# A change to a kernel

A Trainium2 kernel in raw Bass for eight cores. Each change is traced through the code before it is run; then its result is given, and at the end why.

## The inputs

From the reference program:

~~~python
D_MODEL = 1024
BATCH = 1
SEQ = 512
DEPTH = 1
HEAD_DIM = 64
ROPE_THETA = 10000.0
EPS = 1e-6
SWA_Q_HEADS = 8
SWA_KV_HEADS = 2
SWA_WINDOW = 128
SWA_BLOCK = 128
MOBA_HEADS = 8
MOBA_BLOCK = 256
MOBA_TOPK = 3
MOBA_Q_CHUNK = 16
GLA_HEADS = 4
GLA_DK = 64
GLA_DV = 128
GLA_GATE_RANK = 16
GLA_TAU = 16.0
GLA_CHUNK = 64
N_BRANCH = 3
SWA_WIDTH = SWA_Q_HEADS * HEAD_DIM
MOBA_WIDTH = MOBA_HEADS * HEAD_DIM
GLA_WIDTH = GLA_HEADS * GLA_DV
D_FF = -(-8 * D_MODEL // (3 * 256)) * 256
IN_SIZES = (
    SWA_Q_HEADS * HEAD_DIM, SWA_KV_HEADS * HEAD_DIM, SWA_KV_HEADS * HEAD_DIM,
    MOBA_HEADS * HEAD_DIM, MOBA_HEADS * HEAD_DIM, MOBA_HEADS * HEAD_DIM,
    GLA_HEADS * GLA_DK, GLA_HEADS * GLA_DK, GLA_HEADS * GLA_DV,
    GLA_GATE_RANK, GLA_HEADS * GLA_DV,
    N_BRANCH * D_MODEL,
)
D_IN = sum(IN_SIZES)
kernel_name = "hybrid_swa_moba_gla_block"
_drawn_inputs = setup_inputs
def setup_inputs(seed: int = 0) -> dict:
    key = jax.random.key(seed)
    ks = jax.random.split(key, 24)
    f32 = jnp.float32
    nrm = lambda k, shape, scale: jax.random.normal(k, shape, f32) * scale
    gain = lambda k, shape: 1.0 + 0.05 * jax.random.normal(k, shape, f32)
    return {
        "x": nrm(ks[0], (BATCH, SEQ, D_MODEL), 1.0),
        "positions": jnp.broadcast_to(jnp.arange(SEQ, dtype=jnp.int32), (BATCH, SEQ)),
        "attn_norm": gain(ks[1], (DEPTH, D_MODEL)),
        "w_in": nrm(ks[2], (DEPTH, D_MODEL, D_IN), D_MODEL ** -0.5),
        "swa_q_norm": gain(ks[3], (DEPTH, HEAD_DIM)),
        "swa_k_norm": gain(ks[4], (DEPTH, HEAD_DIM)),
        "swa_sinks": nrm(ks[5], (DEPTH, SWA_Q_HEADS), 0.5),
        "moba_q_norm": gain(ks[6], (DEPTH, HEAD_DIM)),
        "moba_k_norm": gain(ks[7], (DEPTH, HEAD_DIM)),
        "gla_w_alpha": nrm(ks[8], (DEPTH, GLA_GATE_RANK, GLA_HEADS * GLA_DK), GLA_GATE_RANK ** -0.5),
        "gla_b_alpha": nrm(ks[9], (DEPTH, GLA_HEADS * GLA_DK), 0.1),
        "gla_out_norm": gain(ks[10], (DEPTH, GLA_DV)),
        "w_branch_swa": nrm(ks[11], (DEPTH, SWA_WIDTH, D_MODEL), SWA_WIDTH ** -0.5),
        "w_branch_moba": nrm(ks[12], (DEPTH, MOBA_WIDTH, D_MODEL), MOBA_WIDTH ** -0.5),
        "w_branch_gla": nrm(ks[13], (DEPTH, GLA_WIDTH, D_MODEL), GLA_WIDTH ** -0.5),
        "w_out": nrm(ks[14], (DEPTH, D_MODEL, D_MODEL), D_MODEL ** -0.5),
        "ffn_norm": gain(ks[15], (DEPTH, D_MODEL)),
        "w_ffn_gate": nrm(ks[16], (DEPTH, D_MODEL, D_FF), D_MODEL ** -0.5),
        "w_ffn_up": nrm(ks[17], (DEPTH, D_MODEL, D_FF), D_MODEL ** -0.5),
        "w_ffn_down": nrm(ks[18], (DEPTH, D_FF, D_MODEL), D_FF ** -0.5),
    }
def setup_inputs(seed=0):
    import zlib
    import numpy as np
    out = dict(_drawn_inputs(seed))
    spreads = {}
    factors = {'swa_q_norm': 8.0,
     'swa_k_norm': 8.0,
     'swa_sinks': 200.0,
     'moba_q_norm': 8.0,
     'moba_k_norm': 8.0,
     'gla_b_alpha': 3.664,
     'gla_out_norm': 2.91}
    for name, (base, spread) in spreads.items():
        noise = np.random.default_rng([zlib.crc32(name.encode()), seed]).standard_normal(out[name].shape)
        drawn = base * np.exp(spread * noise) if base else spread * noise
        out[name] = __import__('jax').numpy.asarray(drawn.astype(out[name].dtype))
    for name, factor in factors.items():
        out[name] = (out[name] * factor).astype(out[name].dtype)
    return out
~~~

## The kernel

This version passes the check below. Parts that the changes do not touch are left out, as marked.

~~~python
from contextlib import ExitStack
import numpy as np
import concourse.bass as bass
from concourse import mybir
F32 = mybir.dt.float32
F32R = mybir.dt.float32r
BF16 = mybir.dt.bfloat16
I32 = mybir.dt.int32
ALU = mybir.AluOpType
ACT = mybir.ActivationFunctionType
AX_X = mybir.AxisListType.X
NCORES = 8
P = 128
D = 1024
S = 512
OWN = S // NCORES
T = S // P
K = D // P
HD = 64
HEADS = 8
KV = 2
PAIRS = HEADS // 2
GH, GDK, GDV = 4, 64, 128
GK = GH * GDK
RANK = 16
F = 2816
FH = F // 2
FK = F // P
WIN = 2 * P
EPS = 1e-6
NEG = -1e30
PAST = S - OWN
C_QA, C_KA, C_VA, C_QB, C_KB, C_VB = 0, 512, 640, 768, 1280, 1792
C_QG, C_KG, C_VG, C_LOW, C_R, C_GATE = 2304, 2560, 2816, 3328, 3344, 3856
KGA_W = GK + RANK
PANELS = [("kga", K, KGA_W, 4, (1, 1, 1, 1, 2, 2)), ("kb", K, 512, 4, 4), ("q", K, 1024, 0, 2), ("gate0", K, 1024, 0, 2),
# ... lines 37 to 40 left out
FW = [512, 512, FH - 1024]
# ... lines 42 to 44 left out
CHUNK = 8192
SLOTS = 13
SCRATCH = 256
MORE_SLOTS = [("rope", ("gate1", 2)), ("keys_T", ("gate1", 4)), ("linear_values", ("gate2", 4)), ("decays", ("gate2", 4)),
              ("first_rests", ("vb", 0)), ("first_rows", ("vb", 0)), ("last_rests", ("vb", K - 1)),
              ("last_rows", ("vb", K - 1)), ("probabilities", ("br2", 2))]
MORE_SLOT = {}
ALL_SLOTS = SLOTS
# ... lines 53 to 55 left out
def pieces(kt, per):
    sizes = per if isinstance(per, tuple) else [min(per, kt - k) for k in range(0, kt, per)]
    first = [sum(sizes[:n]) for n in range(len(sizes))]
    return list(zip(first, sizes))
CHUNKS = []
AT = {}
STEP = {}
DONE = {}
CHUNK_STEP = []
_n = _off = 0
for _name, _kt, _w, _blocks, _per in PANELS:
    _starts = dict(pieces(_kt, _per))
    for _k in range(_kt):
        if _k in _starts:
# ... lines 70 to 72 left out
            _off += P * _cols
        AT[_name, _k] = (len(CHUNKS) - 1, (_k - _first) * _w)
        if _k == _kt - 1 and _blocks:
            for _t in range(_blocks):
                _n += 1
# ... lines 78 to 82 left out
STREAM = _off
KV_STEPS = [(name, k, w) for name, kt, w, blocks, _ in PANELS if blocks for k in range(kt)]
KV_AT = {(name, k): n for n, (name, k, w) in enumerate(KV_STEPS)}
HI_RING = 4
PLACE = []
AT_ONCE = -1
# ... lines 89 to 91 left out
for _i in range(len(CHUNKS)):
    if not _free:
        _free.append((PLACE[_freed][0], _freed))
        _free += [(MORE_SLOT[name], _freed) for name, past in MORE_SLOTS if AT[past][0] == _freed]
        _freed += 1
    _s, _dep = _free.pop(0)
    _uses[_s] += 1
    PLACE.append((_s, _uses[_s], _dep))
HEAD = 16
X_PIECES = [(0, 1), (1, 2), (2, 3), (3, 4), (4, 6), (6, 8)]
X_PIECE = {k: n for n, (a, b) in enumerate(X_PIECES) for k in range(a, b)}
WARM_UP = 8
COLS = [slice(0, 256), slice(256, 512)]
HALVES_ORDER = [0, 1, 4, 5, 2, 3, 6, 7]
SS_Q = T * HEADS
Q_FG, Q_GQ, Q_GKB, Q_GKA, Q_SINK, Q_GLAG, NS = 0, 8, 72, 136, 200, 204, 208
def build_layer(nc, x_head, x_T, x_own, small_in, weights, out):
    ctx = ExitStack()
    with ctx:
        def sem(name):
            return ctx.enter_context(nc.semaphore(name))
        R_RING = 384
        assert nc.sbuf_base <= R_RING, nc.sbuf_base
        R_H = R_RING + SLOTS * CHUNK
        R_WHI = R_H + 2 * K * S * 4
        R_ROPE = R_WHI + HI_RING * 2048
        R_LA = R_ROPE + 8192
        R_KB = R_LA + 8192
        R_VG = R_KB + T * 512 * 4
        R_REST = R_VG + T * 512 * 4
        assert K * S * 2 == CHUNK
        def at(name, shape, dt, offset):
            return nc.alloc_sbuf_tensor_at(name, shape, dt, offset=offset)
        R_VB = R_REST
        R_KGA = R_VB + T * 512 * 4
        R_KT = R_KGA + T * GK * 4
# ... lines 128 to 151 left out
        invf = at("invf", [P, HD // 2], F32, R_LA + 4096 + 2560)
        x_all = at("x_all", [P, HEAD + K * S], F32, R_KB - HEAD * 4)
        xT = x_all[:, HEAD:].rearrange("p (k s) -> p k s", k=K)
        gcol, posi, unseen = x_all[:, 0:K], x_all[:, K:K + T + 1].bitcast(I32), x_all[:, K + T + 1:K + T + 2]
        kb = at("kb", [P, T, HEADS, HD], F32, R_KB)
        vg = at("vg", [P, T, 512], F32, R_VG)
        off = [R_REST]
        def small(name, shape, dt=F32):
            n = 1
            for v in shape[1:]:
                n *= v
            t = at(name, shape, dt, off[0])
            off[0] += -(-n * (2 if dt == BF16 else 4) // 32) * 32
            return t
        vb = small("vb", [P, T, HEADS, HD])
        sq_a = at("sq_a", [P, K // 2, S], F32, R_VB)
        sq_b = at("sq_b", [P, K // 2, S], F32, R_KT)
        la_h = at("la_h", [P, T + 2, GK], F32R, R_VB)
        la_l = at("la_l", [P, T + 2, GK], F32R, R_KT)
        act_f = at("act_f", [P, FH], F32, R_VB)
        th = at("th", [P, 512], F32, R_VB + FH * 4)
        kga = small("kga", [P, T, GK])
        osb = at("osb", [P, 2, GDV], F32, R_KGA)
        osq = at("osq", [P, 2, GDV], F32, R_KGA + 1024)
        ybT = at("ybT", [P, PAIRS, OWN], F32, R_KGA + 1024)
        tg1 = at("tg1", [P, 512], F32, R_KGA + 2048)
        vgo = at("vgo", [OWN, 2, GDV], F32, R_KGA)
        st = at("st", [P, 2, GDV], F32, R_KGA + 1024)
        kT = small("kT", [P, PAIRS, S])
        x_ab = at("x_ab", [P, 512], F32, off[0])
        kva = small("kva", [P, 2, 2 * P])
        R_KAT = off[0]
        kaT = small("kaT", [P, WIN])
        yaT = at("yaT", [P, PAIRS, OWN], F32, R_KAT)
        R_QT = off[0]
        qT = small("qT", [P, PAIRS, P])
        raw_m = at("raw_m", [P, 4, P], F32, R_QT)
        mT = at("mT", [P, K, OWN], F32, R_QT)
        qf = small("qf", [P, 512])
        hO = small("hO", [P, K, OWN])
        qex = small("qex", [P, 2 * GDK])
        qd = small("qd", [P, 2 * GDK])
        decT = small("decT", [P, 4, OWN])
        am = small("am", [P, 2, OWN])
        ctri = small("ctri", [P, OWN])
        R_LOW = off[0]
# ... lines 198 to 201 left out
        R_CTK = off[0]
# ... lines 203 to 213 left out
        mask_w = small("mask_w", [P, WIN], BF16)
        ident = small("ident", [P, P])
        identb = small("identb", [P, P], BF16)
        after_m = small("after_m", [P, P], F32R)
# ... lines 218 to 226 left out
        ry = small("ry", [P, 48])
        ru = small("ru", [P, 48])
        rr = small("rr", [P, 9])
        mx = small("mx", [P, 8])
        den = small("den", [P, 8])
        esk = small("esk", [P, PAIRS])
        tg0 = small("tg0", [P, 512])
        tg = [tg0[:, :], tg1[:, :], tg2[:, :]]
        assert off[0] <= nc.sbuf_top, off[0]
        qn = qf[:, :].rearrange("p (h d) -> p h d", d=HD)
        PS = ctx.enter_context(nc.psum_tensor("PS", [P, 8, 512], F32))
        w_landed = [sem(f"w_landed{s}") for s in range(ALL_SLOTS)]
        xT_landed = [sem(f"xT_landed{n}") for n in range(len(X_PIECES))]
        small_landed = sem("small_landed")
        r_ready, r2_ready = sem("r_ready"), sem("r2_ready")
        own_landed = sem("own_landed")
        out_landed = [sem(f"out_landed{n}") for n in range(2)]
        pe_steps = sem("pe_steps")
        hi_done, lo_done = sem("hi_done"), sem("lo_done")
        act_seq, dve_seq, pool_seq = sem("act_seq"), sem("dve_seq"), sem("pool_seq")
        consts, freqs, ones_set = sem("consts"), sem("freqs"), sem("ones_set")
        x_squared, hT_hi, hT_lo, hO_ready = (sem(n) for n in ("x_squared", "hT_hi", "hT_lo", "hO_ready"))
        sq_added, x_sums = sem("sq_added"), sem("x_sums")
        ang_ready, sin_done, tables_done = sem("ang_ready"), sem("sin_done"), sem("tables_done")
        kga_out, low_T, low_out, z_done, z_read = (sem(n) for n in ("kga_out", "low_T", "low_out", "z_done", "z_read"))
        soft_done, la_ready, la_rounded, la_split = (sem(n) for n in ("soft_done", "la_ready", "la_rounded", "la_split"))
        sums_done, decay_done, qdecay_out = (sem(n) for n in ("sums_done", "decay_done", "qdecay_out"))
        kdec_ready, qdec_ready, dec_T, dec_out = (sem(n) for n in ("kdec_ready", "qdec_ready", "dec_T", "dec_out"))
        kb_out, q_out, kva_out = sem("kb_out"), sem("q_out"), sem("kva_out")
        kb_roped, q_roped, ka_roped = sem("kb_roped"), sem("q_roped"), sem("ka_roped")
        kT_T, kT_out, qT_T, qT_out, kaT_out = (
# ... lines 258 to 275 left out
        BANK = {"q": 0, "gate0": 1, "gate1": 0, "rqg": 4, "gate2": 0, "br0": 4, "br2": 3, "br1": 7, "out": 3,
                "fg0": 4, "fu0": 5, "fg1": 6, "fu1": 7, "fg2": 0, "fu2": 1, "down0": 4, "down1": 5}
        KV_BANK = {"kga": (0, 1, 2, 3), "kb": (4, 5, 6, 7), "kva": (0, 0), "vg": (6, 7, 1, 5), "vb": (6, 7, 1, 5)}
        PM_BANK = (6, 7, 1, 5)
        PMT_BANK = (3, 0, 2, 4)
        PW_BANK = (2, 3)
        T_BANK = (2, 0)
        BANK2 = {"br1": 5, "out": 6}
        def rows_of(i, h):
            half = h if i < 2 else 1 - h
            return slice(half * OWN, (half + 1) * OWN)
        def slot_of(name, k, c0, c1):
            chunk, first = AT[name, k]
            return ring[PLACE[chunk][0]][:, first + c0:first + c1]
        def lo_of(name, k, w):
            chunk, first = AT[name, k]
            return ring_lo[PLACE[chunk][0]][:, first:first + w]
        def landed(engine, name, k):
            chunk, first = AT[name, k]
            if first == 0:
                s, use, _ = PLACE[chunk]
                engine.wait_ge(w_landed[s], 16 * use)
        @block.sync
        def _(sp_):
            def load_xT(n):
                k0, k1 = X_PIECES[n]
                if n == 0:
                    sp_.dma_start(x_all[:, 0:HEAD + S], x_head).then_inc(xT_landed[n], 16)
                else:
                    src = bass.AP(x_T.tensor, (k0 - 1) * P * S, [[(k1 - k0) * S, P], [1, (k1 - k0) * S]])
                    sp_.dma_start(xT[:, k0:k1, :].rearrange("p k s -> p (k s)"), src).then_inc(xT_landed[n], 16)
            load_xT(0)
            for i, (first, cols) in enumerate(CHUNKS):
                s, use, dep = PLACE[i]
                if dep != AT_ONCE:
                    sp_.wait_ge(pe_steps, CHUNK_STEP[dep])
                if dep == AT["vb", 0][0] and PLACE[i - 1][2] != dep:
                    sp_.dma_start(x_ab[:, :], x_own).then_inc(own_landed, 16)
                src = bass.AP(weights.tensor, first, [[cols, P], [1, cols]])
                sp_.dma_start(ring[s][:, 0:cols], src).then_inc(w_landed[s], 16)
                if i + 1 < len(X_PIECES):
                    load_xT(i + 1)
                if i == AT["kb", 0][0]:
                    sp_.dma_start(smalls[:, :], small_in).then_inc(small_landed, 16)
            for n, c in enumerate(COLS):
                sp_.wait_ge(y_final, n + 1)
                sp_.dma_start(out[:, c], x_ab[:, c]).then_inc(out_landed[n], 16)
            for n in range(2):
                sp_.wait_ge(out_landed[n], 16)
        @block.gpsimd
        def _(pool):
            G = nc.gpsimd
            seq = [0]
            def link(ins):
                seq[0] += 1
                ins.then_inc(pool_seq, 1)
                pool.wait_ge(pool_seq, seq[0])
            def keep(tile, op, base, step, mult, fill):
                n = tile.shape[1]
                return G.affine_select(out=tile, in_=tile, compare_op=op, fill=fill, base=base,
                                       pattern=[[step, n]], channel_multiplier=mult)
            link(G.memset(ident[:, :], 0.0))
            G.iota(column[:, :], pattern=[[1, S]], base=0, channel_multiplier=0, allow_small_or_imprecise_dtypes=True)
            keep(ident[:, :], ALU.not_equal, 0, -1, 1, 1.0).then_inc(consts, 1)
            after, own, past = raw_m[:, 0, :], raw_m[:, 1, :], raw_m[:, 3, :]
            G.memset(raw_m[:, 0:3, :], 1.0)
            G.memset(ctri[:, :], 1.0)
# ... lines 343 to 345 left out
            keep(after, ALU.is_gt, 0, -1, 1, 0.0)
            keep(own[:, 0:OWN], ALU.is_gt, 0, -1, 1, 0.0)
            keep(own[:, OWN:P], ALU.is_ge, OWN, 1, -1, 0.0)
            for d in (0, OWN, -OWN):
                link(keep(fold[:, :], ALU.not_equal, d, -1, 1, 1.0))
            link(G.memset(past[0:OWN, :], 1.0))
            link(G.memset(own[OWN:P, 0:OWN], 0.0))
            link(G.memset(own[0:OWN, OWN:P], 0.0))
            for h in range(2):
                link(keep(ctri[h * OWN:(h + 1) * OWN, :], ALU.is_ge, 0, 1, -1, 0.0))
            link(G.tensor_copy(identb[:, :], ident[:, :]))
            for n, m in enumerate((after_m, own_m, ones_r, past_m)):
                G.tensor_copy(m[:, :], raw_m[:, n, :])
            G.tensor_copy(cmask[:, :], ctri[:, :]).then_inc(consts, 1)
            pool.wait_ge(consts, 2)
            pool.wait_ge(xT_landed[0], 16)
            link(G.tensor_scalar(kmask[:, :], column[:, :], unseen, NEG, ALU.is_lt, ALU.mult))
            for h in range(2):
                rows = slice(h * OWN, (h + 1) * OWN)
                link(keep(kmask[rows, PAST:S], ALU.is_ge, 0, -1, 1, NEG))
            link(G.tensor_copy(mask_m[:, :], kmask[:, :]))
            for h in range(2):
                rows = slice(h * OWN, (h + 1) * OWN)
                link(keep(kmask[rows, S - WIN:S], ALU.is_gt, S - WIN - PAST + P, 1, -1, NEG))
            G.tensor_copy(mask_w[:, :], kmask[:, S - WIN:S]).then_inc(consts, 1)
        @block.scalar
        def _(act):
            A = nc.scalar.activation
            seq = [0]
            def link(ins):
                seq[0] += 1
                ins.then_inc(act_seq, 1)
                act.wait_ge(act_seq, seq[0])
            def round_hi(ns):
                for n in ns:
                    name, k, w = KV_STEPS[n]
                    landed(act, name, k)
                    if n >= HI_RING:
                        act.wait_ge(pe_steps, STEP[KV_STEPS[n - HI_RING][:2]])
                    A(whi[n % HI_RING][:, 0:w], slot_of(name, k, 0, w), ACT.Copy).then_inc(hi_done, 1)
            def steps(name):
                return range(KV_AT[name, 0], KV_AT[name, 0] + K)
            act.wait_ge(ones_set, 1)
            A(rr[:, 7:8], ones[:, 0:1], ACT.Copy)
            for k in range(K):
                act.wait_ge(xT_landed[X_PIECE[k]], 16)
                A(hT_h[:, k, :], xT[:, k, :], ACT.Copy, scale=gcol[:, k:k + 1]).then_inc(hT_hi, 1)
                round_hi(steps("kga")[k:k + 1])
            for k in range(K):
                if k % 2 == 0:
                    round_hi(steps("kb")[k // 2:k // 2 + 1])
                sq = sq_a[:, k, :] if k < K // 2 else sq_b[:, k - K // 2, :]
                A(sq, xT[:, k, :], ACT.Square).then_inc(x_squared, 1)
            act.wait_ge(ang_ready, 1)
            A(ang[:, 0:2, :, :], ang[:, 0:2, :, :], ACT.Sin).then_inc(sin_done, 1)
            round_hi(steps("kb")[K // 2:])
            act.wait_ge(r_ready, 1)
            act.wait_ge(hO_ready, 1)
            for t in range(T):
                act.wait_ge(pe_steps, DONE["kb", t])
                A(kb[:, t, :, :], PS[:, KV_BANK["kb"][t], :].rearrange("p (h d) -> p h d", d=HD), ACT.Copy,
                  scale=rr[:, t:t + 1])
                A(kb_sq[:, t, :], PS[:, KV_BANK["kb"][t], :], ACT.Square, scale=rr[:, t:t + 1]).then_inc(kb_out, 1)
            round_hi(steps("kva")[:4])
            act.wait_ge(pe_steps, DONE["q", 0])
            A(qf[:, :], PS[:, 0, :], ACT.Copy, scale=rr[:, 4:5]).then_inc(q_out, 1)
            act.wait_ge(z_read, 1)
            last = A(sp[:, :, :], PS[:, 4:8, 0:GK], ACT.Abs)
            link(last)
            link(A(sp[:, :, :], sp[:, :, :], ACT.Exp, scale=-1.0))
            A(sp[:, :, :], sp[:, :, :], ACT.Ln, bias=1.0).then_inc(soft_done, 1)
            round_hi(steps("kva")[4:])
            act.wait_ge(la_ready, 1)
            A(la_h[:, :, :], la[:, :, :], ACT.Copy).then_inc(la_rounded, 1)
            def gate(b):
                act.wait_ge(pe_steps, DONE[f"gate{b}", 0])
                A(tg[b], PS[:, BANK[f"gate{b}"], :], ACT.Tanh, scale=rr[:, 5:6]).then_inc(gate_out, 1)
            gate(0)
            act.wait_ge(pe_steps, DONE["kva", 1])
            for t in range(2):
                A(kva[:, t, :], PS[:, 0, t * 2 * P:(t + 1) * 2 * P], ACT.Copy,
                  scale=rr[:, T - 2 + t:T - 1 + t]).then_inc(kva_out, 1)
            round_hi(steps("vg")[:4])
# ... lines 429 to 438 left out
            for i in range(PAIRS):
                act.wait_ge(kT_T, i + 1)
                A(kT[:, i, :], PS[:, 2 + i % 2, :], ACT.Copy).then_inc(kT_out, 1)
            act.wait_ge(qT_T, 1)
            A(qT[:, :, :], PS[:, 0, :].rearrange("p (i n) -> p i n", i=PAIRS), ACT.Copy).then_inc(qT_out, 1)
            for t in range(T):
                act.wait_ge(pe_steps, DONE["vg", t])
                A(vg[:, t, :], PS[:, KV_BANK["vg"][t], :], ACT.Copy, scale=rr[:, t:t + 1]).then_inc(vg_out, 1)
            act.wait_ge(kdec_ready, 1)
            act.wait_ge(vg_out, T)
            A(vgo[:, :, :], vg[OWN:P, T - 1, :].rearrange("p (i e v) -> p i e v", e=2, v=GDV)[:, :, 0, :],
              ACT.Copy).then_inc(vgo_out, 1)
            round_hi(steps("vb")[:4])
            for n, i in enumerate((0, 2, 1, 3)):
                act.wait_ge(m_max, n + 1)
# ... lines 454 to 464 left out
            A(pwT[:, 0:2, :, :], PS[:, PW_BANK[0], :].rearrange("p (i t n) -> p i t n", i=2, t=2),
              ACT.Copy).then_inc(pw_out, 1)
            act.wait_ge(y_done, 1)
            A(yaT[:, :, :], PS[:, 4, 0:PAIRS * OWN].rearrange("p (i n) -> p i n", i=PAIRS),
              ACT.Copy).then_inc(y_out, 1)
            act.wait_ge(o_done, 1)
            for t, f in ((osb, ACT.Copy), (osq, ACT.Square)):
# ... lines 472 to 474 left out
            round_hi(steps("vb")[4:6])
# ... lines 476 to 479 left out
            round_hi(steps("vb")[6:])
            for i in (0, 2):
                act.wait_ge(pm_T, i + 1)
                A(pmT[:, i, :, :], PS[:, PMT_BANK[i], :].rearrange("p (t n) -> p t n", t=T), ACT.Copy).then_inc(pm_out, 1)
            for t in range(T):
                act.wait_ge(pe_steps, DONE["vb", t])
                A(vb[:, t, :, :], PS[:, KV_BANK["vb"][t], :].rearrange("p (h d) -> p h d", d=HD), ACT.Copy,
                  scale=rr[:, t:t + 1]).then_inc(vb_out, 1)
            for n in range(2):
                act.wait_ge(m_T, n + 1)
                rows = PS[:, T_BANK[n], 0:4 * OWN].rearrange("p (k h n) -> p k h n", h=2, n=OWN)
                for half in range(2):
                    k = 4 * half + 2 * n
                    A(mT[:, k:k + 2, :], rows[:, :, half, :], ACT.Copy, scale=0.5).then_inc(m_out, 1)
            act.wait_ge(x2_ready, 2)
            A(th[:, :], x_ab[:, :], ACT.Square, accum_out=ss[:, 0:1]).then_inc(x2_sq, 1)
            act.wait_ge(r2_ready, 1)
            for g in range(3):
# ... lines 498 to 502 left out
        def _(dve):
            V = nc.vector
            seq = [0]
            def link(ins):
                seq[0] += 1
                ins.then_inc(dve_seq, 1)
                dve.wait_ge(dve_seq, seq[0])
            FACTOR = 64 / 9
            def mean_square(rows, a, n, scale):
                link(V.tensor_scalar(rv[rows, a:n], ss[rows, a:n], FACTOR * scale, FACTOR * EPS, ALU.mult, ALU.add))
            def rsqrt(rows, a, n):
                v, y, u = rv[rows, a:n], ry[rows, a:n], ru[rows, a:n]
                link(V.tensor_scalar(y.bitcast(I32), v.bitcast(I32), 1, None, ALU.logical_shift_right))
                link(V.tensor_scalar(y.bitcast(I32), y.bitcast(I32), -1.0, float(0x5F3759DF), ALU.mult, ALU.add))
                link(V.tensor_tensor(u, y, y, ALU.mult))
                link(V.scalar_tensor_tensor(u, u, -0.5, v, ALU.mult, ALU.mult))
                link(V.scalar_tensor_tensor(y, u, 1.5, y, ALU.add, ALU.mult))
                link(V.tensor_tensor(u, y, y, ALU.mult))
                link(V.tensor_tensor(u, u, v, ALU.mult))
                link(V.scalar_tensor_tensor(u, u, -10 / 3, u, ALU.add, ALU.mult))
                link(V.scalar_tensor_tensor(y, u, 5.0, y, ALU.add, ALU.mult))
# ... lines 524 to 530 left out
            def split_lo(ns):
                for n in ns:
                    name, k, w = KV_STEPS[n]
                    dve.wait_ge(hi_done, n + 1)
                    V.tensor_tensor(lo_of(name, k, w), slot_of(name, k, 0, w), whi[n % HI_RING][:, 0:w].bitcast(F32),
                                    ALU.subtract).then_inc(lo_done, 1)
            def steps(name):
                return range(KV_AT[name, 0], KV_AT[name, 0] + K)
# ... lines 539 to 581 left out
            def rope(xs, a, b, ct, st_, n, heads, done, at_=0):
                full = [P, n, heads, HD]
                rs = ry[:, at_:at_ + n * heads].rearrange("p (t h) -> p t h", t=n).unsqueeze(3).to_broadcast(full)
                link(V.tensor_tensor(xs, xs, rs, ALU.mult))
                V.tensor_tensor(a, xs, ct.unsqueeze(2).to_broadcast(full), ALU.mult)
                link(V.tensor_tensor(b, xs, st_.unsqueeze(2).to_broadcast(full), ALU.mult))
                V.tensor_tensor(xs[:, :, :, 0:half], a[:, :, :, 0:half], b[:, :, :, half:HD], ALU.add)
                V.tensor_tensor(xs[:, :, :, half:HD], a[:, :, :, half:HD], b[:, :, :, 0:half],
                                ALU.add).then_inc(done, 1)
# ... lines 591 to 623 left out
            split_lo(steps("kva")[:4])
            dve.wait_ge(consts, 3)
            dve.wait_ge(z_done, 1)
            V.tensor_scalar(la[:, 0:T, :], PS[:, 4:8, 0:GK], 0.0, None, ALU.min).then_inc(z_read, 1)
# ... lines 628 to 638 left out
            split_lo(steps("kva")[4:])
            dve.wait_ge(la_rounded, 1)
            V.tensor_tensor(la_l[:, :, :], la[:, :, :], la_h[:, :, :].bitcast(F32), ALU.subtract).then_inc(la_split, 1)
            def rope_keys(n):
                t0 = 2 * n
                rope(kb[:, t0:t0 + 2, :, :], ropa[:, :, :, :], ropb[:, :, :, :], ctk[:, t0:t0 + 2, :],
                     stk[:, t0:t0 + 2, :], 2, HEADS, kb_roped, HEADS * t0)
                dve.wait_ge(kb_roped, n + 1)
# ... lines 647 to 695 left out
            V.tensor_copy(pwT[:, 2:4, :, :],
                          PS[:, PW_BANK[1], :].rearrange("p (i t n) -> p i t n", i=2, t=2)).then_inc(pw_out, 1)
            split_lo(steps("vb")[:4])
            dve.wait_ge(o_out, 1)
            link(V.reduce_sum(ss[:, 0:2], osq[:, :, :], AX_X))
# ... lines 701 to 707 left out
            V.scalar_tensor_tensor(qf[:, :], tg[0], 1.0, PS[:, BANK["br0"], :], ALU.add, ALU.mult).then_inc(br0_read, 1)
            split_lo(steps("vb")[4:])
            for i in (1, 3):
                dve.wait_ge(pm_T, i + 1)
# ... lines 712 to 715 left out
                          .rearrange("p (i n) -> p i n", i=PAIRS)).then_inc(y_out, 1)
            dve.wait_ge(gate_out, 3)
            dve.wait_ge(br0_read, 1)
            dve.wait_ge(pe_steps, DONE["br2", 0])
            link(V.scalar_tensor_tensor(mrg[:, :], tg[2], 1.0, PS[:, BANK["br2"], :], ALU.add, ALU.mult))
            link(V.tensor_tensor(mrg[:, :], mrg[:, :], qf[:, :], ALU.add))
            def half_whole(name, n):
                if n == 0:
                    dve.wait_ge(half_done[name], 1)
                    return PS[:, BANK[name], 0:256]
                dve.wait_ge(pe_steps, DONE[name, 0])
                return PS[:, BANK2[name], 0:256]
            for n, c in enumerate(COLS):
                link(V.scalar_tensor_tensor(qf[:, c], tg[1][:, c], 1.0, half_whole("br1", n), ALU.add, ALU.mult))
                V.tensor_tensor(mrg[:, c], mrg[:, c], qf[:, c], ALU.add).then_inc(merged, 1)
            dve.wait_ge(own_landed, 16)
            dve.wait_ge(m_T, 2)
            for n, c in enumerate(COLS):
                V.tensor_tensor(x_ab[:, c], x_ab[:, c], half_whole("out", n), ALU.add).then_inc(x2_ready, 1)
                dve.wait_ge(h2_T, n + 1)
                rows = PS[:, T_BANK[n], 0:4 * OWN].rearrange("p (k h n) -> p k h n", h=2, n=OWN)
                for half in range(2):
                    k = 4 * half + 2 * n
                    V.tensor_tensor(hO[:, k:k + 2, :], rows[:, :, half, :],
                                    sm[:, Q_FG + k:Q_FG + k + 2].unsqueeze(2).to_broadcast([P, 2, OWN]),
                                    ALU.mult).then_inc(h2_out, 1)
            dve.wait_ge(x2_sum, 1)
            link(V.tensor_scalar(rv[:, 0:1], PS[:, 1, 0:1], FACTOR / D, FACTOR * EPS, ALU.mult, ALU.add))
            rsqrt(every, 0, 1)
            V.tensor_scalar(rr[:, 7:8], ry[:, 0:1], 0.5, None, ALU.mult)
            V.scalar_tensor_tensor(rr[:, 8:9], ry[:, 0:1], 0.5, ry[:, 0:1], ALU.mult, ALU.mult).then_inc(r2_ready, 1)
# ... lines 747 to 762 left out
            for n, c in enumerate(COLS):
                dve.wait_ge(pe_steps, DONE[f"down{n}", 0])
                V.tensor_tensor(x_ab[:, c], x_ab[:, c], PS[:, BANK[f"down{n}"], 0:256], ALU.add).then_inc(y_final, 1)
        @block.tensor
        def _(pe):
            mm = nc.tensor.matmul
            tr = nc.tensor.transpose
            def kv_panel(name, blocks, free=None, before=None, rows_hi=None, rows_lo=None):
                w = next(p[2] for p in PANELS if p[0] == name)
                shared = len(blocks) == 2
                for k in range(K):
                    n = KV_AT[name, k]
                    if before:
                        before(k)
                    def product(j, part):
                        rows = slice(blocks[j] * P, (blocks[j] + 1) * P)
                        c0 = j * w if shared else 0
                        weights_ = lo_of(name, k, w) if part == 2 else whi[n % HI_RING][:, 0:w]
                        return mm(PS[:, KV_BANK[name][j], c0:c0 + w], (hT_l if part == 1 else hT_h)[:, k, rows], weights_,
                                  start=k == 0 and part == 0 and not (shared and j), stop=k == K - 1 and part == 2,
                                  skip_group_check=shared)
                    def wait_for(part):
                        if part == 0:
                            pe.wait_ge(hi_done, n + 1)
                            if rows_hi:
                                pe.wait_ge(rows_hi, k + 1)
                        if part == 1 and rows_lo:
                            pe.wait_ge(rows_lo, k + 1)
                        if part == 2:
                            pe.wait_ge(lo_done, n + 1)
                    if k < K - 1 and not (k == 0 and free):
                        for part in range(3):
                            wait_for(part)
                            for j in range(len(blocks)):
                                last = product(j, part)
                        last.then_inc(pe_steps, 1)
                        continue
                    for part in range(3):
                        wait_for(part)
                    for j in range(len(blocks)):
                        if k == 0:
                            free(j)
                        for part in range(3):
                            last = product(j, part)
                        if k == K - 1:
                            last.then_inc(pe_steps, 1)
                    if k == 0:
                        last.then_inc(pe_steps, 1)
            def pair_panel(name, rowsT, free=None, kt=K, ready=None, ks=None):
                w = next(p[2] for p in PANELS if p[0] == name)
                a = w // 2
                for k in ks or range(kt):
                    landed(pe, name, k)
                    if k == 0 and free:
                        free()
                    if ready:
                        ready(k)
                    lhs = rowsT[:, k, :]
                    mm(PS[0:OWN, BANK[name], 0:a], lhs, slot_of(name, k, 0, a), start=k == 0, stop=k == kt - 1)
                    mm(PS[OWN:P, BANK[name], 0:a], lhs, slot_of(name, k, a, w), start=k == 0,
                       stop=k == kt - 1).then_inc(pe_steps, 1)
            def half_panel(name, rowsT, n, ks, kt=K, ready=None):
                for k in ks:
                    landed(pe, name, k)
                    if ready:
                        ready(k)
                    lhs, bank = rowsT[:, k, :], BANK2[name] if n else BANK[name]
                    mm(PS[0:OWN, bank, 0:256], lhs, slot_of(name, k, 256 * n, 256 * n + 256), start=k == 0, stop=k == kt - 1)
                    last = mm(PS[OWN:P, bank, 0:256], lhs, slot_of(name, k, 512 + 256 * n, 768 + 256 * n), start=k == 0,
                              stop=k == kt - 1)
                    if n:
                        last.then_inc(pe_steps, 1)
                    elif k == kt - 1:
                        last.then_inc(half_done[name], 1)
            pe.wait_ge(ones_set, 1)
            for _ in range(WARM_UP):
                mm(PS[:, 7, 0:P], ones[:, :], ones[:, :], start=True, stop=True)
            kv_panel("kga", range(T), rows_hi=hT_hi, rows_lo=hT_lo)
            def sums_of_squares(k):
                if k != 5:
                    return
                pe.wait_ge(sq_added, 1)
                for t in range(T):
                    mm(PS[:, 0, KGA_W + t:KGA_W + t + 1], sq_a[:, 0, t * P:(t + 1) * P], ones[:, 0:1], start=True,
                       stop=True)
                for h in range(2):
                    last = mm(PS[h * OWN:(h + 1) * OWN, 0, KGA_W + T:KGA_W + T + 1], sq_a[:, 0, PAST:S], ones[:, 0:1],
                              start=True, stop=True)
                last.then_inc(x_sums, 1)
            kv_panel("kb", range(T), None, sums_of_squares)
            pe.wait_ge(kga_out, T + 1)
            pe.wait_ge(consts, 1)
            tr(PS[:, 1, 0:P], low[:, :, :].rearrange("p t r -> p (t r)"), ident[:, :]).then_inc(low_T, 1)
            pe.wait_ge(hO_ready, 1)
            pair_panel("q", hO)
            pe.wait_ge(low_out, 1)
            pe.wait_ge(small_landed, 16)
            pe.wait_ge(kb_out, T)
            for t in range(T):
                r = slice(32 * t, 32 * t + 32)
                last = mm(PS[:, 4 + t, 0:GK], alT[r, :], wal[r, :], start=True, stop=True)
            last.then_inc(z_done, 1)
            pair_panel("gate0", hO)
            kv_panel("kva", (T - 2, T - 1), lambda j: pe.wait_ge(q_out, 1))
            pair_panel("rqg", hO, free=lambda: pe.wait_ge(soft_done, 1))
            pe.wait_ge(la_split, 1)
            for t, terms in enumerate([[(after_m, 0), (ones_r, T + 1)], [(after_m, 1), (ones_r, T)],
                                       [(after_m, 2), (past_m, 3)], [(own_m, 3)]]):
                parts = [(m, part[:, u, :]) for m, u in terms for part in (la_h, la_l)]
                for n, (m, rows) in enumerate(parts):
# ... lines 873 to 876 left out
            def keys_T(pairs):
                pe.wait_ge(kb_roped, 2)
                for i in pairs:
                    if i < 2:
                        pe.wait_ge(decay_done, 1)
                    else:
                        pe.wait_ge(kT_out, i - 1)
                    for t in range(T):
                        last = tr(PS[:, 2 + i % 2, t * P:(t + 1) * P], kb[:, t, 2 * i:2 * i + 2, :]
                                  .rearrange("p h d -> p (h d)"), ident[:, :])
                    last.then_inc(kT_T, 1)
            def queries_T():
                pe.wait_ge(q_roped, 1)
                pe.wait_ge(kva_out, 2)
                for i in range(PAIRS):
                    last = tr(PS[:, 0, i * P:(i + 1) * P], qf[:, i * P:(i + 1) * P], ident[:, :])
                last.then_inc(qT_T, 1)
            def beside_linear_values(k):
                if k == 4:
                    keys_T((0, 1))
                if k == 5:
                    keys_T((2, 3))
                if k == 6:
                    queries_T()
            def linear_values_free(j):
                if j == 2:
                    pe.wait_ge(gate_out, 1)
                if j == 3:
                    pe.wait_ge(qdecay_out, 1)
            kv_panel("vg", range(T), linear_values_free, beside_linear_values)
            pair_panel("gate1", hO, free=lambda: pe.wait_ge(qT_out, 1), ks=range(0, 2))
            pe.wait_ge(r_read, 1)
            pe.wait_ge(ka_roped, 1)
            for t in range(2):
                tr(PS[:, 4, t * P:(t + 1) * P], kva[:, t, 0:P], ident[:, :])
            pe.wait_ge(qdec_ready, 1)
            pe.wait_ge(kdec_ready, 1)
# ... lines 914 to 918 left out
            pair_panel("gate1", hO, ks=range(2, 4))
            pe.wait_ge(consts, 3)
            pe.wait_ge(kT_out, PAIRS)
            pe.wait_ge(vg_out, T)
# ... lines 923 to 931 left out
            def window(i):
                return PS[:, PW_BANK[i // 2], (i % 2) * WIN:(i % 2 + 1) * WIN]
# ... lines 934 to 959 left out
            for i in range(PAIRS):
# ... lines 961 to 964 left out
                if i % 2:
                    last.then_inc(pw_T, 1)
            pair_panel("gate2", hO, free=lambda: pe.wait_ge(gate_out, 2), ks=range(0, 4))
            pe.wait_ge(pw_out, 2)
            pe.wait_ge(a_out, 1)
# ... lines 970 to 977 left out
            def own_out(h):
                return PS[(h // 2) * OWN:(h // 2 + 1) * OWN, 2 + h % 2, 0:GDV]
# ... lines 980 to 987 left out
            pair_panel("gate2", hO, ks=range(4, K))
            pair_panel("br0", yaT, kt=4, free=lambda: pe.wait_ge(y_out, 1))
            def probabilities_T(i):
                pe.wait_ge(m_probs, i + 1)
                for t in range(T):
                    last = tr(PS[:, PMT_BANK[i], t * P:(t + 1) * P], pm[:, i, t * P:(t + 1) * P], ident[:, :])
                last.then_inc(pm_T, 1)
            def beside_values(k):
# ... lines 996 to 1008 left out
                if k == 6:
                    pe.wait_ge(br0_read, 1)
                    probabilities_T(3)
            kv_panel("vb", range(T), lambda j: pe.wait_ge(m_exp, PAIRS), beside_values)
            pe.wait_ge(pm_out, PAIRS)
            pair_panel("br2", ycT, kt=4, ks=range(0, 2))
# ... lines 1015 to 1025 left out
            def rows_T(src, bank, n, c0=0, first=0):
                for j in range(first, n):
                    last = tr(PS[:, bank, j * P:(j + 1) * P], src[:, c0 + j * P:c0 + (j + 1) * P], ident[:, :])
                return last
            def merged_T(n):
                pe.wait_ge(merged, n + 1)
                rows_T(mrg, T_BANK[n], 2, 256 * n).then_inc(m_T, 1)
            def second_T(n):
                pe.wait_ge(x2_ready, n + 1)
                rows_T(x_ab, T_BANK[n], 2, 256 * n).then_inc(h2_T, 1)
            half_panel("br1", ybT, 0, range(0, 4), kt=4)
            half_panel("br1", ybT, 1, range(0, 2), kt=4)
# ... lines 1038 to 1051 left out
            def hidden_T(g):
                pe.wait_ge(f_ready, g + 1)
                if g == 2:
                    pe.wait_ge(f_out, 1)
                rows_T(act_f, 2 + g % 2, FW[g] // P, 512 * g).then_inc(f_T, 1)
            def second_ready(k):
                if k == 0:
                    pe.wait_ge(h2_out, 2)
                if k == 1:
                    second_T(1)
                if k == 4:
                    pe.wait_ge(h2_out, 4)
# ... lines 1064 to 1069 left out
            pair_panel("fu1", hO_halves)
            pair_panel("fg2", hO_halves)
            hidden_T(1)
            pair_panel("fu2", hO_halves)
            def hidden_ready(k):
                if k == 0:
                    pe.wait_ge(f_out, 1)
                if k == 8:
                    hidden_T(2)
                    pe.wait_ge(f_out, 2)
                if k == 16:
                    pe.wait_ge(f_out, 3)
            pair_panel("down0", OrderedRows(aT, DOWN_ORDER), kt=FK, ready=hidden_ready)
            pair_panel("down1", OrderedRows(aT, DOWN_ORDER), kt=FK)
class OrderedRows:
    def __init__(self, tile, order):
        self.tile, self.order = tile, order
    def __getitem__(self, key):
        return self.tile[key[0], self.order[key[1]], key[2]]
DOWN_ORDER = [h * 11 + j for g in (range(0, 4), range(4, 8), range(8, 11)) for h in range(2) for j in g]
def head_order(w):
    return w.reshape(-1, 2, PAIRS, HD).transpose(0, 2, 1, 3).reshape(-1, HEADS * HD)
def stream(w_in, branches, w_out, w_gate, w_up, w_down):
    cols = lambda a, n: w_in[:, a:a + n]
    panel = {
        "kga": np.concatenate([cols(C_KG, GK), cols(C_LOW, RANK)], 1),
        "kb": head_order(cols(C_KB, 512)),
        "q": np.concatenate([head_order(cols(C_QA, 512)), head_order(cols(C_QB, 512))], 1),
        "kva": cols(C_KA, 2 * P),
        "vg": cols(C_VG, 512),
        "rqg": np.concatenate([cols(a + h * n, n) for h in range(2) for a, n in ((C_R, 2 * GDV), (C_QG, 2 * GDK))], 1),
        "vb": head_order(cols(C_VB, 512)),
        "out": w_out.reshape(K, P, D)[HALVES_ORDER].reshape(D, D),
            }
    for b in range(3):
        panel[f"gate{b}"] = cols(C_GATE + b * D, D)
        w = branches[b]
        panel[f"br{b}"] = w if b == 2 else w.reshape(2, PAIRS, HD, D).transpose(1, 0, 2, 3).reshape(512, D)
    c = 0
    for g, w in enumerate(FW):
        for n, m in (("fg", w_gate), ("fu", w_up)):
            rows = m.reshape(K, P, F)[HALVES_ORDER].reshape(D, F)
            panel[f"{n}{g}"] = np.concatenate([rows[:, c:c + w], rows[:, FH + c:FH + c + w]], 1)
        c += w
    rows = w_down.reshape(FK, P, D)[DOWN_ORDER].reshape(F, D)
    for n, c in enumerate(COLS):
        panel[f"down{n}"] = np.concatenate([rows[:, c], rows[:, 512 + c.start:512 + c.stop]], 1)
    parts = []
    for name, kt, w, _, per in PANELS:
        for k, n in pieces(kt, per):
            parts.append(panel[name][k * P:(k + n) * P].reshape(n, P, w).transpose(1, 0, 2).reshape(-1))
    return np.concatenate(parts)
def build_program():
    nc = bass.Bass("TRN2", target_bir_lowering=False, dynamic_dma_scratch_size=SCRATCH)
    def arg(name, shape, dt=F32, kind="ExternalInput"):
        return nc.dram_tensor(name, shape, dt, kind=kind).ap()
    build_layer(nc, arg("in_x_head", [P, HEAD + S]), arg("in_x_T", [(K - 1) * P * S]), arg("in_x_own", [P, 512]),
                arg("in_small", [P, NS + GK]), arg("in_weights", [STREAM]), arg("out", [P, 512], kind="ExternalOutput"))
    return nc
def kernel(x, positions, attn_norm, w_in, swa_q_norm, swa_k_norm, swa_sinks, moba_q_norm, moba_k_norm,
           gla_w_alpha, gla_b_alpha, gla_out_norm, w_branch_swa, w_branch_moba, w_branch_gla, w_out,
           ffn_norm, w_ffn_gate, w_ffn_up, w_ffn_down):
    from concourse.bass_utils import run_bass_kernel_spmd
    a = lambda v: np.ascontiguousarray(np.asarray(v))
    rows = lambda v, n: np.repeat(a(v).reshape(1, -1), n, 0)
    x, positions = a(x)[0], a(positions)[0]
    weights = stream(a(w_in)[0], [a(w_branch_swa)[0], a(w_branch_moba)[0], a(w_branch_gla)[0]], a(w_out)[0],
                     a(w_ffn_gate)[0], a(w_ffn_up)[0], a(w_ffn_down)[0])
    halves = lambda v: np.repeat(a(v).reshape(2, -1), OWN, 0)
    sinks = halves(swa_sinks)
    sinks[:, 2:] = sinks[::-1, 2:]
    packed = np.concatenate([
        a(ffn_norm).reshape(K, P).T, np.concatenate([rows(swa_q_norm, OWN), rows(moba_q_norm, OWN)], 0),
        rows(moba_k_norm, P), rows(swa_k_norm, P), sinks, a(gla_out_norm).reshape(P, 1),
        np.zeros((P, 3), np.float32)], 1)
    w_alpha = np.zeros((T, 32, GK), np.float32)
    w_alpha[:, 0] = a(gla_b_alpha)[0]
    w_alpha[:, 32 - RANK:] = a(gla_w_alpha)[0]
    w_alpha = w_alpha.reshape(P, GK)
    x_padded = np.concatenate([np.zeros((PAST, D), x.dtype), x], 0)
    pos_padded = np.concatenate([np.zeros((PAST,), positions.dtype), positions], 0)
    maps = []
    for c in range(NCORES):
        own = slice(c * OWN, (c + 1) * OWN)
        seen = slice(c * OWN, c * OWN + S)
        pos = np.concatenate([pos_padded[seen].reshape(T, P), np.tile(positions[own], 2).reshape(1, P)], 0)
        x_T = x_padded[seen].T.reshape(K, P, S)
        head = np.concatenate([a(attn_norm).reshape(K, P).T, a(pos.T).astype(np.int32).view(np.float32),
                               np.full((P, HEAD - K - T - 1), PAST - c * OWN, np.float32), x_T[0]], 1)
        pieces = [x_T[k0:k1].transpose(1, 0, 2).reshape(-1) for k0, k1 in X_PIECES[1:]]
        maps.append({
            "in_x_head": a(head), "in_x_T": np.concatenate(pieces),
            "in_x_own": a(x[own].reshape(OWN, 2, 512).transpose(1, 0, 2).reshape(P, 512)),
            "in_small": np.concatenate([packed, w_alpha], 1), "in_weights": weights})
    res = run_bass_kernel_spmd(build_program(), maps, core_ids=list(range(NCORES)))
    out = np.empty((1, S, D), np.float32)
    for c in range(NCORES):
        out[0, c * OWN:(c + 1) * OWN] = res.results[c]["out"].reshape(2, OWN, 512).transpose(1, 0, 2).reshape(OWN, D)
    return out
~~~

## The check

Each version is built for the chip and then run in the instruction-level simulator with its race detector on. The run must end, and the outputs must be finite and agree with the reference within bounds. A version can fail by a data race, a semaphore race, a deadlock, NaN or inf, wrong values, a read of memory that it has not written, or a refusal by the build. The simulator fills memory that was never written with NaN and refuses most reads of bytes that still belong to an earlier tile.

## Change 1, to the kernel above

~~~diff
--- before.py
+++ after.py
@@ -105,7 +105,7 @@
 HALVES_ORDER = [0, 1, 4, 5, 2, 3, 6, 7]
 SS_Q = T * HEADS
 Q_FG, Q_GQ, Q_GKB, Q_GKA, Q_SINK, Q_GLAG, NS = 0, 8, 72, 136, 200, 204, 208
-def build_layer(nc, x_head, x_T, x_own, small_in, weights, out):
+def build_layer(nc, x_head, x_T, small_in, weights, out):
     ctx = ExitStack()
     with ctx:
         def sem(name):
@@ -178,8 +178,8 @@
         vgo = at("vgo", [OWN, 2, GDV], F32, R_KGA)
         st = at("st", [P, 2, GDV], F32, R_KGA + 1024)
         kT = small("kT", [P, PAIRS, S])
-        x_ab = at("x_ab", [P, 512], F32, off[0])
-        kva = small("kva", [P, 2, 2 * P])
+        kva = at("kva", [P, 2, 2 * P], F32, R_VB + 6144)
+        x_ab = small("x_ab", [P, 512])
         R_KAT = off[0]
         kaT = small("kaT", [P, WIN])
         yaT = at("yaT", [P, PAIRS, OWN], F32, R_KAT)
@@ -239,7 +239,7 @@
         xT_landed = [sem(f"xT_landed{n}") for n in range(len(X_PIECES))]
         small_landed = sem("small_landed")
         r_ready, r2_ready = sem("r_ready"), sem("r2_ready")
-        own_landed = sem("own_landed")
+        x_own_T, x_own_out = sem("x_own_T"), sem("x_own_out")
         out_landed = [sem(f"out_landed{n}") for n in range(2)]
         pe_steps = sem("pe_steps")
         hi_done, lo_done = sem("hi_done"), sem("lo_done")
@@ -309,8 +309,6 @@
                 s, use, dep = PLACE[i]
                 if dep != AT_ONCE:
                     sp_.wait_ge(pe_steps, CHUNK_STEP[dep])
-                if dep == AT["vb", 0][0] and PLACE[i - 1][2] != dep:
-                    sp_.dma_start(x_ab[:, :], x_own).then_inc(own_landed, 16)
                 src = bass.AP(weights.tensor, first, [[cols, P], [1, cols]])
                 sp_.dma_start(ring[s][:, 0:cols], src).then_inc(w_landed[s], 16)
                 if i + 1 < len(X_PIECES):
@@ -399,6 +397,8 @@
             act.wait_ge(ang_ready, 1)
             A(ang[:, 0:2, :, :], ang[:, 0:2, :, :], ACT.Sin).then_inc(sin_done, 1)
             round_hi(steps("kb")[K // 2:])
+            act.wait_ge(x_own_T, 1)
+            A(x_ab[:, :].rearrange("p (j n) -> p j n", j=4), PS[:, 0:4, 3 * P:4 * P], ACT.Copy).then_inc(x_own_out, 1)
             act.wait_ge(r_ready, 1)
             act.wait_ge(hO_ready, 1)
             for t in range(T):
@@ -728,7 +728,7 @@
             for n, c in enumerate(COLS):
                 link(V.scalar_tensor_tensor(qf[:, c], tg[1][:, c], 1.0, half_whole("br1", n), ALU.add, ALU.mult))
                 V.tensor_tensor(mrg[:, c], mrg[:, c], qf[:, c], ALU.add).then_inc(merged, 1)
-            dve.wait_ge(own_landed, 16)
+            dve.wait_ge(x_own_out, 1)
             dve.wait_ge(m_T, 2)
             for n, c in enumerate(COLS):
                 V.tensor_tensor(x_ab[:, c], x_ab[:, c], half_whole("out", n), ALU.add).then_inc(x2_ready, 1)
@@ -838,7 +838,14 @@
             for _ in range(WARM_UP):
                 mm(PS[:, 7, 0:P], ones[:, :], ones[:, :], start=True, stop=True)
             kv_panel("kga", range(T), rows_hi=hT_hi, rows_lo=hT_lo)
+            def own_rows_T():
+                pe.wait_ge(consts, 1)
+                for j in range(4):
+                    last = tr(PS[:, j, 3 * P:4 * P], xT[:, j:j + 5:4, PAST:S], ident[:, :])
+                last.then_inc(x_own_T, 1)
             def sums_of_squares(k):
+                if k == 1:
+                    own_rows_T()
                 if k != 5:
                     return
                 pe.wait_ge(sq_added, 1)
@@ -854,7 +861,7 @@
             pe.wait_ge(consts, 1)
             tr(PS[:, 1, 0:P], low[:, :, :].rearrange("p t r -> p (t r)"), ident[:, :]).then_inc(low_T, 1)
             pe.wait_ge(hO_ready, 1)
-            pair_panel("q", hO)
+            pair_panel("q", hO, free=lambda: pe.wait_ge(x_own_out, 1))
             pe.wait_ge(low_out, 1)
             pe.wait_ge(small_landed, 16)
             pe.wait_ge(kb_out, T)
@@ -1123,7 +1130,7 @@
     nc = bass.Bass("TRN2", target_bir_lowering=False, dynamic_dma_scratch_size=SCRATCH)
     def arg(name, shape, dt=F32, kind="ExternalInput"):
         return nc.dram_tensor(name, shape, dt, kind=kind).ap()
-    build_layer(nc, arg("in_x_head", [P, HEAD + S]), arg("in_x_T", [(K - 1) * P * S]), arg("in_x_own", [P, 512]),
+    build_layer(nc, arg("in_x_head", [P, HEAD + S]), arg("in_x_T", [(K - 1) * P * S]),
                 arg("in_small", [P, NS + GK]), arg("in_weights", [STREAM]), arg("out", [P, 512], kind="ExternalOutput"))
     return nc
 def kernel(x, positions, attn_norm, w_in, swa_q_norm, swa_k_norm, swa_sinks, moba_q_norm, moba_k_norm,
@@ -1159,7 +1166,6 @@
         pieces = [x_T[k0:k1].transpose(1, 0, 2).reshape(-1) for k0, k1 in X_PIECES[1:]]
         maps.append({
             "in_x_head": a(head), "in_x_T": np.concatenate(pieces),
-            "in_x_own": a(x[own].reshape(OWN, 2, 512).transpose(1, 0, 2).reshape(P, 512)),
             "in_small": np.concatenate([packed, w_alpha], 1), "in_weights": weights})
     res = run_bass_kernel_spmd(build_program(), maps, core_ids=list(range(NCORES)))
     out = np.empty((1, S, D), np.float32)
~~~

### Trace

Step 1. The hunks, in order.
- `build_layer` loses `x_own`.
- `kva` becomes an alias at `R_VB + 6144` (2048 B). `x_ab` becomes the `small` at kva's old offset (2048 B), so `off[0]` does not grow.
- `own_landed` goes; `x_own_T` and `x_own_out` come.
- sync loses the DMA into `x_ab`.
- ACT gains a wait on `x_own_T` and one copy from `PS[:, 0:4, 384:512]` into `x_ab`.
- DVE waits `x_own_out` in place of `own_landed`.
- PE gains `own_rows_T`, four transposes into banks 0 to 3, called at k == 1 of panel kb.
- Panel q gains `free=lambda: pe.wait_ge(x_own_out, 1)`.
- `build_program` and `maps` lose `in_x_own`.

Step 2. Is anything still using the removed input? The `x_own` argument, its call argument and its map entry all go; its only DMA goes, and the only printed wait on `own_landed` is replaced. The three remaining calls line up with the signature `x_head, x_T, small_in, weights, out`. This closes.

Step 3. Does the new `kva` place hold live bytes? From `R_VB`, `la_h` is 6 * 256 * 4 = 6144 B, so it ends exactly where `kva` starts. `sq_a` is 4 * 512 * 4 = 8192 B, so `kva` covers its row 3. ACT writes `kva` after `act.wait_ge(r_ready, 1)`, and that rests on the sums over `sq_a[:, 0, :]`, which follow the adding of all squares. `vb` is 8192 B and its t = 3 row is `kva`. ACT writes `vb` after `act.wait_ge(y_done, 1)`, whose product is the natural last reader of the values in `kva`; that product is in left-out lines. `th` and `act_f` come later still. Some aliases (lines 128 to 151 and 198 to 213) are left out. Nothing printed collides.

Step 4. Does the early write of `x_ab` hit another buffer? It follows `kT`, which is 4 * 512 * 4 = 8192 B from `R_KT`. `sq_b` (8192 B) and `la_l` (6144 B) both end at or before that point, and `raw_m` starts at `R_QT`, later. Nothing printed lies on `x_ab` from its write until DVE adds to it.

Step 5. Are the values right? `xT[:, j:j+5:4, PAST:S]` picks panels j and j + 4; for j = 3, `3:8:4` gives 3 and 7. The operand is [128, 2, 64], 128 columns in all. The transposed row h * 64 + s holds feature 128 * (j + 4h) + n of token s, so over j the row holds features 512h to 512h + 511. That is the layout of the removed `x[own].reshape(OWN, 2, 512).transpose(1, 0, 2)`. The last 64 columns of the padded window are rows c * 64 to c * 64 + 63 of x, the own rows. `xT` itself stays raw, since scaling goes to `hT_h`. The values hold.

Step 6. Is the operand legal? It sits in SBUF in fp32, partitions come from dim 0, and the later steps (2048 B, 4 B) stay within the row. The other transposes pass a flattened 2-D operand, and this one is 3-D; whether the builder accepts that shape is not shown. A read of four banks by one ACT instruction has a counterpart in `PS[:, 4:8, 0:GK]`. A small doubt remains about the 3-D shape.

Step 7. Has `xT` landed, and is it still there? Panel kga made PE wait `hT_hi` up to 8, and ACT's eighth increment follows all `xT_landed` waits. `kb` overwrites the `xT` bytes from ACT only after `act.wait_ge(x_own_T, 1)` on the same queue. `consts` 1 is the ident increment. The reads are ordered on the printed lines.

Step 8. Is there a cycle? ACT reaches the `x_own_T` wait after rounding kb steps n = 12 to 15. With `HI_RING = 4`, n = 15 waits for n = 11, kb k = 3. PE runs the transposes before k = 1, whose inputs need only n = 9, rounded earlier. ACT then copies; PE at q waits for `x_own_out`. No cycle forms.

Step 9. Do the transposes spoil kga's results, still in banks 0 to 3? They write columns 384 to 511; kga holds 0 to 271, and the five sums go to bank 0, columns 272 to 276. The Trainium skill's PSUM page says a starting write clears bits over the bank, not data, and kga's groups are finished. The kga drain needs the row scales, which come after `x_sums`, so no reader should touch these banks at k = 1. The data survive.

Step 10. What orders ACT's read of banks 0 to 3 against other users of those banks? PE at k = 5 runs `pe.wait_ge(sq_added, 1)` and then writes `PS[:, 0, KGA_W + t:...]`, bank 0, all four quadrants. `sq_added` rests on the squares, which ACT issues before `round_hi(steps("kb")[K // 2:])`, hence before the copy. So PE can enter the sums without the copy having run.

In the other direction, the copy waits `x_own_T` (k = 1) and comes after n = 15, which waits only for kb k = 3. Nothing makes the copy wait for k = 5. The first wait on `x_own_out` in PE's order is in `pair_panel("q", ...)`, after the whole of kb. `r_ready`, which does follow the sums, is waited for by ACT only after the copy.

So ACT's read of bank 0 and PE's write of bank 0 are unordered. The columns are disjoint (384 to 511 against 272 to 276), but bank and quadrants are the same. The Trainium skill's PSUM page says such accesses by two engines at once are a collision whatever the address, and that guarding must go by bank and quadrant.

Step 11. Are there further pairs? `tr(PS[:, 1, 0:P], low...)` writes bank 1 after `kga_out` and `consts`, still before q's wait. If DVE alone drains kga, this too is unordered against the copy; those lines are left out. The drains of banks 0 to 3 after `x_sums` would be reads beside ACT's read, also named as colliding.

Step 12. Might timing hide it? The copy becomes ready near k = 4 of kb, since the ring releases n = 15 after k = 3, and the sums come one step later. On a typical schedule the copy may well finish first. That is luck and not an ordering: a late weight chunk for kb k = 7 delays ACT, while PE's sums at k = 5 do not need that chunk.

Step 13. Other code guards by bank. Panel kva has both tiles in bank 0, and ACT waits `DONE["kva", 1]` before reading either; `BANK2` puts the second half of br1 and out in another bank. The new copy lacks such a guard against the sums.

Step 14. Weighing. Layout, values, aliases and progress hold on the printed lines. The fault met first is the unordered bank 0 pair at k == 5, PE's sums against ACT's `x_ab` copy; the low transpose in bank 1 may be next. The lesser risks are a check that looks only at bytes or actual overlap, which would let it pass, and the 3-D transpose operand. The forecast is a PSUM bank conflict reported as a data race.

Verdict before the run: it fails with a data race (chance of passing: 36 in 100).

### Result

The version was refused by the build.

~~~text
AssertionError: matmul: the stationary operand (lhsT) lowers to [[4112, 128], [2048, 2], [1, 64]], which must be a [K, M] pattern with exactly one free dimension (got 3 dims including the partition dim); slice or rearrange lhsT so its free dims merge (the compiler back end: "RHS AP can only have one free dimension")
  line 859, in _: kv_panel("kb", range(T), None, sums_of_squares)
  line 776, in kv_panel: before(k)
  line 848, in sums_of_squares: own_rows_T()
  line 844, in own_rows_T: last = tr(PS[:, j, 3 * P:4 * P], xT[:, j:j + 5:4, PAST:S], ident[:, :])
~~~

## Trying a fix

The builder refuses the stationary operand of `tr`. `xT[:, j:j + 5:4, PAST:S]` lowers to [2048, 2], [1, 64]: two panels four rows of 512 apart, 64 columns each. These cannot merge into one free dimension, so the doubt of step 6 was the build fault, set off by the transpose line of `own_rows_T`. A repair must give each transpose one panel, `xT[:, j + 4 * h, PAST:S]`, and place its 64 output rows at `h * OWN`, as the paired matmuls do; the layout stays. Step 10's fault stands behind it: `sums_of_squares` writes bank 0 while ACT may be copying banks 0 to 3. A wait for `x_own_out` before the sums orders that pair and the later `low` transpose; the wait in panel q comes too late for both.

~~~diff
--- before.py
+++ after.py
@@ -842,5 +842,6 @@
                 pe.wait_ge(consts, 1)
                 for j in range(4):
-                    last = tr(PS[:, j, 3 * P:4 * P], xT[:, j:j + 5:4, PAST:S], ident[:, :])
+                    for h in range(2):
+                        last = tr(PS[h * OWN:(h + 1) * OWN, j, 3 * P:4 * P], xT[:, j + 4 * h, PAST:S], ident[:, :])
                 last.then_inc(x_own_T, 1)
             def sums_of_squares(k):
@@ -849,4 +850,5 @@
                 if k != 5:
                     return
+                pe.wait_ge(x_own_out, 1)
                 pe.wait_ge(sq_added, 1)
                 for t in range(T):
~~~

Each stationary operand now has one free dimension of 64, and the eight outputs fill the same rows and columns. The new wait cannot close a cycle on printed lines: PE at k == 5 has finished kb k = 4, so ACT is past `ang_ready`, and its remaining roundings need only kb k = 3. Space is unchanged. The risk left is in omitted lines: an alias over the new `kva` or `x_ab`, or a DVE read of banks 0 to 3 before the sums. Chance of passing: 80 in 100.

The patched version was refused by the build.

~~~text
DOES NOT COMPILE: (Matmult: I-1293)Source Kernel "build_program:"File "kernel.py",line 845 [INTERNAL_ERROR] [NCC_IBIR151] PSUM partition on transpose matrix multiplication outputs must be 0, got partition 64 instead!
[cut]
~~~

### A second try, on top of the first

The first fault is gone: the stationary shape is now accepted, and a second rule shows. The message, cut after its first frames, says that a transpose's output must start at PSUM partition 0 and got 64. That is the `h == 1` call, whose output begins at `h * OWN` = 64, so the first patch fell short in its choice of instruction. Two-panel operands are refused and transposes cannot reach the upper half, but an ordinary matmul can: `sums_of_squares` and `pair_panel` both write `PS[OWN:P, ...]`. With `xT[:, j + 4 * h, PAST:S]` stationary and `ident` moving, `lhsT.T @ rhs` is the same 64 by 128 transposed block. A repair therefore uses `mm` with `start=True, stop=True` for both halves. No other printed transpose starts its output above partition 0. The early wait for `x_own_out` stays.

~~~diff
--- before.py
+++ after.py
@@ -843,5 +843,6 @@
                 for j in range(4):
                     for h in range(2):
-                        last = tr(PS[h * OWN:(h + 1) * OWN, j, 3 * P:4 * P], xT[:, j + 4 * h, PAST:S], ident[:, :])
+                        last = mm(PS[h * OWN:(h + 1) * OWN, j, 3 * P:4 * P], xT[:, j + 4 * h, PAST:S], ident[:, :],
+                                  start=True, stop=True)
                 last.then_inc(x_own_T, 1)
             def sums_of_squares(k):
~~~

Both operands are fp32, the output is 128 columns in one bank, and the form matches the sums that already write at partition 64. The product adds only zeros to each value, so any rounding should stay far inside the bounds. Counts and space are unchanged, and the last of the eight matmuls raises `x_own_T` once. What remains is an alias or an early reader in omitted lines, which neither build refusal has tested. Chance of passing: 83 in 100.

The patched version passed the check.

The build and every simulated check accept the eight matmuls with the early wait; neither hunk was tested alone, and the patched version was not run on a chip. It cures the fault and keeps the whole change. "transposes cannot reach the upper half" is false: one of `xT[:, j + 4, PAST - OWN:S]` starts at partition 0 and fills rows 64 to 127; panel j could then overwrite rows 0 to 63. The sums no longer overlap the copy.

## Why change 1 failed

The rule comes from the first message: a stationary operand must be a [K, M] pattern with exactly one free dimension. Merging the two free dims of the slice would need an outer step of 64, the length of the inner run. Before the change, `x_ab` was filled by a DMA, and the printed transposes took one contiguous run of columns or a `rearrange` of adjacent dims, so none broke the rule.

The second refusal gives a rule of its own: a transpose's output must start at PSUM partition 0. It binds the start of the output and not its extent, and the first patch brought it in, since the change itself wrote all 128 partitions from 0. An ordinary fp32 matmul is free of it, as the sums at `PS[h * OWN:(h + 1) * OWN, ...]` show.

On a chip. The build refuses this version, so no program exists and nothing reaches a chip.

The trace in hindsight. Step 6 went wrong. It had the right operand, noted that "The other transposes pass a flattened 2-D operand, and this one is 3-D", then left "a small doubt". It tested partitions and bytes, not whether the two free dims merge. Its byte count was also wrong: the outer step is 2048 elements, which is 8192 B, not 2048 B, though it still stays within the row. The printed code pointed there: `low` and `kb` go to `tr` through `rearrange` into one free dim, which their contiguous layout allows. Step 14 then ranked this below a race, although a build refusal comes before any run.

The arithmetic of steps 3, 5, 8 and 9 recounts correctly. Step 2 miscounts: five `arg` calls remain, not three. Step 12's example is false: panel kb comes in pieces of four, so k = 4 to 7 share one weight chunk, and PE's sums at k == 5 follow the product at k = 4, which needs that same chunk.

The second fault, in step 10, was never run alone: the build refused both versions before the last. On the printed lines the order is indeed missing. The patched version supplies it: `pe.wait_ge(x_own_out, 1)` now stands before the sums at k == 5.

To carry over. When a change passes a strided multi-dim slice as the stationary operand of a matmul or transpose, write out its [step, count] pairs and check that the free dims merge into one, before weighing any ordering between engines. When a repair splits a transpose, check also the partition at which each output starts.
